# A change to a kernel

A Trainium2 kernel in raw Bass for eight cores. Each change is traced through the code before it is run; then its result is given, and at the end why.

## The inputs

From the reference program:

~~~python
D_MODEL = 1024
BATCH = 8
SEQ = 2048
DEPTH = 1
GRID_W = 64
CTX_LEN = 256
HEAD_DIM = 64
N_HEADS = 16
N_KV_HEADS = 4
GROUP = N_HEADS // N_KV_HEADS
ROPE_AXIS_DIM = HEAD_DIM // 2
ROPE_THETA = 10000.0
Q_BLOCK = 128
N_FGROUPS = 4
FGROUP_DIM = 128
N_BRANCH = 2
Q_W = N_HEADS * HEAD_DIM
KV_W = N_KV_HEADS * HEAD_DIM
F_W = N_FGROUPS * FGROUP_DIM
K_END = Q_W + KV_W
V_END = K_END + KV_W
F_END = V_END + F_W
IN_W = F_END + N_BRANCH * D_MODEL
D_FF = ((8 * D_MODEL // 3 + 255) // 256) * 256
EPS = 1e-6
kernel_name = 'hybrid_gqa_fnet_dit_layer'
def setup_inputs(seed: int = 0) -> dict:
    key = jax.random.key(seed)
    ks = jax.random.split(key, 18)
    def nrm(k, shape, scale):
        return jax.random.normal(k, shape, jnp.float32) * scale
    return {
        'x': nrm(ks[0], (BATCH, SEQ, D_MODEL), 1.0),
        'c': nrm(ks[1], (BATCH, D_MODEL), 1.0),
        'ctx': nrm(ks[2], (BATCH, CTX_LEN, D_MODEL), 1.0),
        'c_ctx': nrm(ks[3], (D_MODEL,), 1.0),
        'w_ada': nrm(ks[4], (DEPTH, D_MODEL, 6 * D_MODEL), 0.5 * D_MODEL ** -0.5),
        'b_ada': nrm(ks[5], (DEPTH, 6 * D_MODEL), 0.01),
        'g_norm_mix': 1.0 + nrm(ks[6], (DEPTH, D_MODEL), 0.1),
        'g_norm_ffn': 1.0 + nrm(ks[7], (DEPTH, D_MODEL), 0.1),
        'w_in': nrm(ks[8], (DEPTH, D_MODEL, IN_W), D_MODEL ** -0.5),
        'b_gate': nrm(ks[9], (DEPTH, N_BRANCH * D_MODEL), 0.1),
        'g_q': 1.0 + nrm(ks[10], (DEPTH, HEAD_DIM), 0.1),
        'g_k': 1.0 + nrm(ks[11], (DEPTH, HEAD_DIM), 0.1),
        'w_attn_proj': nrm(ks[12], (DEPTH, Q_W, D_MODEL), Q_W ** -0.5),
        'w_fourier_proj': nrm(ks[13], (DEPTH, F_W, D_MODEL), F_W ** -0.5),
        'w_o': nrm(ks[14], (DEPTH, D_MODEL, D_MODEL), D_MODEL ** -0.5),
        'w_gate_up': nrm(ks[15], (DEPTH, D_MODEL, 2 * D_FF), D_MODEL ** -0.5),
        'w_down': nrm(ks[16], (DEPTH, D_FF, D_MODEL), D_FF ** -0.5),
        'g_final': 1.0 + nrm(ks[17], (D_MODEL,), 0.1),
    }
~~~

## The kernel

This version passes the check below. Parts that the changes do not touch are left out, as marked.

~~~python
import numpy as np
import ml_dtypes
import concourse.bass as bass
import concourse.mybir as mybir
from concourse.bass_utils import run_bass_kernel_spmd
F32 = mybir.dt.float32
BF16 = mybir.dt.bfloat16
U8 = mybir.dt.uint8
AF = mybir.ActivationFunctionType
ALU = mybir.AluOpType
AX = mybir.AxisListType
D = 1024
S = 2048
CTX = 256
NT = S // 128
NCT = CTX // 128
NKT = NT + NCT
HD = 64
# ... lines 19 to 25 left out
class View:
    __slots__ = ("ap", "sp", "lo", "hi")
    def __init__(self, ap, sp, lo, hi):
        self.ap, self.sp, self.lo, self.hi = ap, sp, lo, hi
class _Node:
    __slots__ = ("id", "eng", "kind", "fn", "cost", "preds", "succs", "npend", "ready", "start", "finish",
                 "pos", "inc", "num", "dma", "nbytes", "is_output", "tk", "prio", "mode")
    def __init__(self, id_, eng, kind, fn, cost):
        self.id, self.eng, self.kind, self.fn, self.cost = id_, eng, kind, fn, cost
# ... lines 35 to 43 left out
        self.nbytes = 0
        self.is_output = False
        self.tk = None
# ... lines 47 to 52 left out
class Tracker:
    ENGS = ("pe", "act", "dve", "pool", "sp")
    LAT = {"pe": 390.0, "act": 190.0, "dve": 190.0, "pool": 300.0, "sp": 100.0}
# ... lines 56 to 68 left out
    def _edges(self, n, reads, writes):
        is_dma = n.kind == "dma"
        for v in reads:
            for r in self.recs[v.sp]:
                if r.lo < v.hi and v.lo < r.hi and (r.kind == "w" or (v.sp == "ps" and r.node.eng != n.eng)):
                    self._edge(r.node, n, is_dma)
        for v in writes:
            for r in self.recs[v.sp]:
# ... lines 77 to 88 left out
    def _record(self, n, reads, writes):
        for v in writes:
            lst = self.recs[v.sp]
            lst[:] = [r for r in lst if not (v.lo <= r.lo and r.hi <= v.hi)]
            lst.append(_Rec(v.lo, v.hi, "w", n))
        for v in reads:
            self.recs[v.sp].append(_Rec(v.lo, v.hi, "r", n))
# ... lines 96 to 112 left out
    def dma(self, qname, pool, out_ap, in_ap, reads=(), writes=(), is_output=False, nbytes=0):
        n = _Node(len(self.nodes), qname, "dma", None, 900.0 if qname == "pool" else 100.0)
        n.dma = (out_ap, in_ap, pool)
        n.nbytes = nbytes
# ... lines 117 to 122 left out
    def schedule(self):
        import heapq
        for n in self.nodes:
            n.npend = len(n.preds)
            for p in n.preds:
                p.succs.append(n)
        free = {e: 0.0 for e in self.ENGS}
        wait_h = {e: [] for e in self.ENGS}
# ... lines 131 to 137 stand in the diff
        remaining = len(self.nodes)
        while remaining:
            best = None
            for e in self.ENGS:
                wh, rh = wait_h[e], run_h[e]
                while wh and wh[0][0] <= free[e]:
                    _, i, nd = heapq.heappop(wh)
                    heapq.heappush(rh, (nd.prio, i, nd))
# ... lines 146 to 153 left out
            st, _, e, from_run = best
            n = None
            if e == "pe":
                top = run_h[e][0][2] if from_run else wait_h[e][0][2]
                if top.prio >= self.LOW:
                    soon = [it for it in wait_h[e][:40] if it[2].prio < self.LOW and it[0] <= st + self.AHEAD_NS]
                    if soon:
# ... lines 161 to 163 left out
                        st, _, n = it
            if n is None:
                if from_run:
                    _, _, n = heapq.heappop(run_h[e])
                else:
                    _, _, n = heapq.heappop(wait_h[e])
            if e == "pe" and n.mode != pe_mode:
                pe_mode = n.mode
                st += self.SWITCH_NS
# ... lines 173 to 181 stand in the diff
            n.pos = len(order[e])
            order[e].append(n)
            remaining -= 1
            for sc in n.succs:
                if n.kind == "dma":
                    lat = 100.0
                elif sc.eng == n.eng:
                    lat = 80.0 if sc.preds[n] else 0.0
# ... lines 190 to 199 left out
    def emit_plan(self):
        plan = {e: [] for e in self.ENGS}
        pools = {p: dict(n=k, vals=[0] * k, last=[None] * k, rr=0) for p, k in self.npools.items()}
        for e in self.ENGS:
            for n in self.order[e]:
                if n.kind == "dma":
# ... lines 206 to 210 left out
                    n.tk = (n.dma[2], si, p["vals"][si], prev)
                    p["last"][si] = n
        out_nodes = []
        for e in self.ENGS:
            seen = {}
            pl = plan[e]
            def wait_on(p):
                if p.kind == "dma":
                    pool, si, val, _ = p.tk
# ... lines 220 to 230 left out
            for n in self.order[e]:
# ... lines 232 to 234 left out
                if n.kind == "dma":
                    prev = n.tk[3]
# ... lines 237 to 242 left out
        for n in out_nodes:
            pool, si, val, _ = n.tk
            if seen.get((pool, si), -1) < val:
                seen[(pool, si)] = val
                plan["sp"].append(("wait_dma", pool, si, val))
# ... lines 248 to 254 left out
    def replay_one(self, nc, name, h, sems, dma_sems):
        for it in self.plan[name]:
# ... lines 257 to 262 left out
            else:
                n = it[1]
                if n.kind == "dma":
                    out_ap, in_ap, pool = n.dma
                    h.dma_start(out=out_ap, in_=in_ap).then_inc(dma_sems[pool][n.tk[1]], 16)
# ... lines 268 to 271 left out
def build(debug=False):
    nc = bass.Bass("TRN2", target_bir_lowering=False)
    K = Tracker()
    K.add_pool("sp", 8)
# ... lines 276 to 282 left out
    badac_d = din("b_ada_col", [128, 48])
    bada_d = din("b_ada", [6 * D])
    gcols_d = din("gcols", [128, 32])
    gq_d = din("g_q", [HD])
    gk_d = din("g_k", [HD])
    gfin_d = din("g_final", [D])
    wq_d = din("w_q", [2, 128, 4096])
    wkv_d = din("w_kv", [128, 4096])
    wf_d = din("w_f", [128, 4096])
# ... lines 292 to 295 left out
    ident_d = din("ident", [128, 128], BF16)
    ropek_d = din("rope_k", [128, NKT * 128])
    ropeq_d = din("rope_q", [4, 128, 512])
    cs_d = din("dft_cs", [128, 256], BF16)
# ... lines 300 to 306 left out
    SB = es.enter_context(nc.sbuf_tensor("SB", [128, SB_BYTES], U8))
    PS = es.enter_context(nc.psum_tensor("PS", [128, 4096], F32))
    sems = {n: es.enter_context(nc.semaphore("s_" + n)) for n in ("pe", "act", "dve", "pool", "sp")}
    dma_sems = {p: [es.enter_context(nc.semaphore("d_%s%d" % (p, i))) for i in range(8)] for p in ("sp", "pool")}
    esz = {F32: 4, BF16: 2, U8: 1}
    KB = 1024
    def sb(off, dt, shape, p0=0, p1=128):
        off = int(off)
        n = int(np.prod(shape))
        nb = n * esz[dt]
        assert off + nb <= SB_BYTES, (off, nb)
        ap = SB[p0:p1, off:off + nb].bitcast(dt)
        if len(shape) == 2:
            ap = ap.rearrange("p (a b) -> p a b", a=shape[0])
        elif len(shape) == 3:
            ap = ap.rearrange("p (a b c) -> p a b c", a=shape[0], b=shape[1])
        elif len(shape) == 4:
            ap = ap.rearrange("p (a b c d) -> p a b c d", a=shape[0], b=shape[1], c=shape[2])
        return View(ap, "sb", off, off + nb)
    def bank(b, nb=1):
        return View(PS[:, b * 512:(b + nb) * 512], "ps", b * 2048, (b + nb) * 2048)
    def bank_bf(b):
        return View(PS[:, b * 512:(b + 1) * 512].bitcast(BF16), "ps", b * 2048, (b + 1) * 2048)
    def sub(v, ap):
        return View(ap, v.sp, v.lo, v.hi)
    def rng(v, ap, elo, ehi, es_):
        return View(ap, v.sp, v.lo + elo * es_, v.lo + ehi * es_)
# ... lines 334 to 352 left out
    def mm(out, lhsT, rhs, start, stop):
        return K.op("pe", lambda h: h.matmul(out.ap, lhsT=lhsT.ap, rhs=rhs.ap, start=start, stop=stop),
                    reads=[lhsT, rhs], writes=[out], cost=max(30.0, 2.0 + 0.418 * fsz(rhs)))
    def mms(parts, mode=0, cost=None):
        def fn(h):
            for o_, l_, r_, st_, sp_ in parts:
                ins = h.matmul(o_.ap, lhsT=l_.ap, rhs=r_.ap, start=st_, stop=sp_)
            return ins
        if cost is None:
            cost = sum(max(30.0, 2.0 + 0.418 * fsz(p[2])) for p in parts)
        reads, seen = [], set()
        for p in parts:
            for v in (p[1], p[2]):
                if (v.sp, v.lo, v.hi) not in seen:
                    seen.add((v.sp, v.lo, v.hi))
                    reads.append(v)
        writes, seen = [], set()
        for p in parts:
            if (p[0].lo, p[0].hi) not in seen:
                seen.add((p[0].lo, p[0].hi))
                writes.append(p[0])
        return K.op("pe", fn, reads=reads, writes=writes, cost=cost, mode=mode)
    def half(b, h):
        lo = b * 2048
        return View(PS[h * 64:(h + 1) * 64, b * 512:(b + 1) * 512], "ps", lo, lo + 2048)
    def group(b, nk, lhs, rhs, more=False):
        for k in range(nk):
            mm(bank(b), lhs(k), rhs(k), k == 0, k == nk - 1 and not more)
    def trs(pairs, ident):
        def fn(h):
            for o_, i_ in pairs:
                ins = h.transpose(out=o_.ap, in_=i_.ap, identity=ident.ap)
            return ins
        return K.op("pe", fn, reads=[p[1] for p in pairs] + [ident], writes=[p[0] for p in pairs], cost=64.0 * len(pairs))
    def act(out, in_, func, scale=1.0, bias=None, accum=None, late=0):
        reads = flat([in_])
        kw = {}
        if isinstance(scale, View):
            reads.append(scale)
            kw["scale"] = scale.ap
        else:
            kw["scale"] = float(scale)
        if isinstance(bias, View):
            reads.append(bias)
            kw["bias"] = bias.ap
        elif bias is not None:
            kw["bias"] = float(bias)
        writes = [out]
        if accum is not None:
            writes.append(accum)
            kw["accum_out"] = accum.ap
        return K.op("act", lambda h: h.activation(out=out.ap, in_=in_.ap, func=func, **kw),
                    reads=reads, writes=writes, cost=ecost("act", in_), late=late)
    def tt(eng, out, a, b, op, per=1.04, late=0):
        return K.op(eng, lambda h: h.tensor_tensor(out=out.ap, in0=a.ap, in1=b.ap, op=op),
                    reads=[a, b], writes=[out], cost=(1600.0 if op == ALU.pow else ecost(eng, out, per)), late=late)
    def ts(eng, out, a, s1, op0, s2=None, op1=None, per=0.55, late=0):
        reads = [a]
        a1 = s1.ap if isinstance(s1, View) else float(s1)
        if isinstance(s1, View):
            reads.append(s1)
        a2 = None
        if s2 is not None:
            a2 = s2.ap if isinstance(s2, View) else float(s2)
            if isinstance(s2, View):
                reads.append(s2)
        if op1 is None:
            return K.op(eng, lambda h: h.tensor_scalar(out=out.ap, in0=a.ap, scalar1=a1, scalar2=None, op0=op0),
                        reads=reads, writes=[out], cost=ecost(eng, out, per), late=late)
        return K.op(eng, lambda h: h.tensor_scalar(out=out.ap, in0=a.ap, scalar1=a1, scalar2=a2, op0=op0, op1=op1),
                    reads=reads, writes=[out], cost=ecost(eng, out, per), late=late)
    def stt(eng, out, a, s, b, op0, op1, late=0):
        reads = [a, b]
        sa = s.ap if isinstance(s, View) else float(s)
        if isinstance(s, View):
            reads.append(s)
        return K.op(eng, lambda h: h.scalar_tensor_tensor(out=out.ap, in0=a.ap, scalar=sa, in1=b.ap, op0=op0, op1=op1),
                    reads=reads, writes=[out], cost=ecost(eng, out), late=late)
    def cp(eng, out, in_, outs=None, late=0):
        w = outs if outs is not None else [out]
        if eng == "act":
            return K.op("act", lambda h: h.copy(out=out.ap, in_=in_.ap), reads=[in_], writes=w, cost=ecost("act", in_), late=late)
        return K.op(eng, lambda h: h.tensor_copy(out=out.ap, in_=in_.ap), reads=[in_], writes=w, cost=ecost(eng, out), late=late)
# ... lines 436 to 439 left out
    def reduce_sum(out, in_):
        return K.op("dve", lambda h: h.tensor_reduce(out=out.ap, in_=in_.ap, axis=AX.X, op=ALU.add),
                    reads=[in_], writes=[out], cost=ecost("dve", in_))
    def load(dst, src_ap, q="sp", after=()):
        return K.dma(q, q, dst.ap, src_ap, reads=list(after), writes=[dst], nbytes=(dst.hi - dst.lo) * 128)
    def spill(dst, src):
        return K.dma("sp", "sp", dst.ap, src.ap, reads=[src], writes=[dst], nbytes=(src.hi - src.lo) * 128)
    def refill(dst, src):
        return K.dma("sp", "sp", dst.ap, src.ap, reads=[src], writes=[dst], nbytes=(dst.hi - dst.lo) * 128)
    def loadw(dst, src_ap, after=()):
        return K.dma("pool", "pool", dst.ap, src_ap, reads=list(after), writes=[dst], nbytes=fsz(dst) * 128 * 4)
    def store(dst_ap, src, is_output=True):
        return K.dma("sp", "sp", dst_ap, src.ap, reads=[src], is_output=is_output, nbytes=(src.hi - src.lo) * 128)
    c_o = 0
    ident = sb(c_o, BF16, (128,)); c_o += 256
    cond = sb(c_o, F32, (8, 2)); c_o += 64
    scond = sb(c_o, BF16, (8, 2)); c_o += 32
    badac = sb(c_o, F32, (48,)); c_o += 192
    gcols = sb(c_o, F32, (32,)); c_o += 128
    modraw = sb(c_o, F32, (4, 8, 2)); c_o += 256
    modc = sb(c_o, F32, (6, 8)); c_o += 192
# ... lines 461 to 463 left out
    gq_bc = sb(c_o, F32, (64,)); c_o += 256
    gk_bc = sb(c_o, F32, (64,)); c_o += 256
    cs_t = sb(c_o, BF16, (256,)); c_o += 512
    fx_t = sb(c_o, BF16, (4, 1)); c_o += 32
    ones = sb(c_o, BF16, (2, 128)); c_o += 512
    scond_bc = sb(c_o, BF16, (8, 128)); c_o += 2048
# ... lines 470 to 472 left out
    hT = sb(13.5 * KB, BF16, (4, 8, 512))
    qT = sb(45.5 * KB, BF16, (4, 8, 512))
    kT = sb(77.5 * KB, BF16, (2, NKT * 128))
    V = sb(86.5 * KB, BF16, (NKT, 256))
    NPT = 6
    PTs = [sb((95.5 + 2 * i) * KB, BF16, (1024,)) for i in range(NPT)]
    NSUM = 7
    sums = [sb((107.5 + 2 * i) * KB, BF16, (1024,)) for i in range(NSUM)]
    ptmp = sb(121.5 * KB, BF16, (1024,))
    ptmp_f = sb(121.5 * KB, F32, (512,))
    xs = sb(123.5 * KB, F32, (512,))
    rd = sb(125.5 * KB, F32, (512,))
    attnTs = [sb((127.5 + 8 * i) * KB, BF16, (8, 512)) for i in range(4)]
# ... lines 486 to 503 stand in the diff
    memset("dve", ones, 0.0)
# ... lines 505 to 515 stand in the diff
    def ada_load(s_, v, hf):
        loadw(s_, wada_d[v * 2 + hf].rearrange("p (k n) -> p k n", k=8))
    def ada_cols(s_, vi, hf, b):
        v = (0, 1, 3, 4)[vi]
        pc = bank(b)
        for cc in range(4):
            mms([(sub(pc, pc.ap[:, cc * 2:cc * 2 + 2]), sub(s_, s_.ap[:, k, cc * 128:(cc + 1) * 128]),
                  sub(scond, scond.ap[:, k, :]), k == 0, k == 7) for k in range(8)], cost=8 * 62.0)
        c0 = v * 8 + hf * 4
        tt("dve", rng(modraw, modraw.ap[:, vi, hf * 4:hf * 4 + 4, :], vi * 16 + hf * 8, vi * 16 + hf * 8 + 8, 4),
# ... lines 526 to 570 stand in the diff
        act(dst, dst, AF.Exp, scale=-0.5)
    def rstd(dst, ms, n=1):
        ts("pool", dst, ms, EPS, ALU.add)
        tt("pool", dst, dst, sub(mhalf, mhalf.ap[:, 0:n]), ALU.pow)
    def hsl(t, k):
        if t >= NT:
            o = (t - NT) * 128
            return rng(hcT, hcT.ap[:, k, o:o + 128], k * 256 + o, k * 256 + o + 128, 2)
        o = (t // 4) * 4096 + k * 512 + (t % 4) * 128
        return rng(hT, hT.ap[:, t // 4, k, (t % 4) * 128:(t % 4) * 128 + 128], o, o + 128, 2)
    def hchunk(tb, k):
        o = tb * 4096 + k * 512
        return rng(hT, hT.ap[:, tb, k, :], o, o + 512, 2)
    bank_i = [0]
    bank_set = [list(range(8))]
    def next_bank():
        b = bank_set[0][bank_i[0] % len(bank_set[0])]
# ... lines 588 to 614 stand in the diff
                m = 2
            ts("dve", v, v, rng(modc, modc.ap[:, m, k:k + 1], m * 8 + k, m * 8 + k + 1, 4), ALU.mult,
               rng(modc, modc.ap[:, m + 1, k:k + 1], m * 8 + 8 + k, m * 8 + 9 + k, 4), ALU.add, per=0.27)
# ... lines 618 to 655 stand in the diff
        cp("act", sub(qT, qT.ap[:, qb, hf * 4:hf * 4 + 4, tl * 128:(tl + 1) * 128]),
           sub(pk, pk.ap[:, 0:512].rearrange("p (c t) -> p c t", c=4)),
           outs=[rng(qT, qT.ap, o, o + 128, 2) for o in (qb * 4096 + (hf * 4 + c) * 512 + tl * 128 for c in range(4))])
    slot_i = [0]
    def wslot(shape):
        s_ = sb(slot_o[slot_i[0] % 2], BF16, shape)
        slot_i[0] += 1
        return s_
    groups = []
    def add_group(minqb, atoms, fn, need, *key):
        groups.append((minqb, atoms, fn, need) + key)
    fb = sb(143.5 * KB, F32, (2048,))
    eo = sb(135.5 * KB, F32, (2, 1024))
    FA = sb(159.5 * KB, BF16, (4, 4, 512))
    G = View(qT.ap[:, 0:2, :, :].rearrange("p q c t -> p (q c t)").rearrange("p (a b c d) -> p a b c d", a=4, b=4, c=4), "sb", qT.lo, qT.lo + 16 * KB)
    Wfs = {}
    def rev(v, lo, n):
# ... lines 673 to 679 stand in the diff
        b = next_bank()
        group(b, 8, lambda k: sub(w, w.ap[:, k, fg * 128:fg * 128 + 128]), lambda k: hchunk(tb, k))
        t0 = tb * 512
        cp("act" if tb % 2 else "dve", rng(fb, fb.ap[:, t0:t0 + 512], t0, t0 + 512, 4), bank(b))
        if tb < 3:
            return
        ev = sub(eo, eo.ap[:, 0, :])
        od = sub(eo, eo.ap[:, 1, :])
        L = 40
        tt("dve", sub(ev, ev.ap[:, 1:1024]), sub(fb, fb.ap[:, 1:1024]), rev(fb, 2047, 1023), ALU.add, late=L)
        tt("dve", sub(od, od.ap[:, 1:1024]), sub(fb, fb.ap[:, 1:1024]), rev(fb, 2047, 1023), ALU.subtract, late=L)
        far = lambda a: rng(FA, FA.ap[:, fg, a, :], (fg * 4 + a) * 512, (fg * 4 + a + 1) * 512, 2)
        f0, f1 = sub(fb, fb.ap[:, 0:1]), sub(fb, fb.ap[:, 1024:1025])
        tt("dve", sub(far(0), FA.ap[:, fg, 0, 0:1]), f0, f1, ALU.add, late=L)
        tt("dve", sub(far(1), FA.ap[:, fg, 1, 0:1]), f0, f1, ALU.subtract, late=L)
        tt("dve", sub(far(0), FA.ap[:, fg, 0, 1:512]), sub(ev, ev.ap[:, 1:512]), rev(ev, 1023, 511), ALU.add, late=L)
        tt("dve", sub(far(1), FA.ap[:, fg, 1, 1:512]), sub(ev, ev.ap[:, 1:512]), rev(ev, 1023, 511), ALU.subtract, late=L)
        tt("dve", sub(far(2), FA.ap[:, fg, 2, 1:512]), sub(od, od.ap[:, 1:512]), rev(od, 1023, 511), ALU.subtract, late=L)
        tt("dve", sub(far(3), FA.ap[:, fg, 3, 1:512]), sub(od, od.ap[:, 1:512]), rev(od, 1023, 511), ALU.add, late=L)
        cp("dve", sub(far(3), FA.ap[:, fg, 3, 0:1]), sub(od, od.ap[:, 512:513]), late=L)
        memset("dve", sub(far(2), FA.ap[:, fg, 2, 0:1]), 0.0)
        cp("dve", rng(fx_t, fx_t.ap[:, fg, :], fg, fg + 1, 2), sub(ev, ev.ap[:, 512:513]), late=L)
    DF = {}
    def dft_load():
        tabs = []
        for i in range(2):
            s_ = sb((175.5 + 8 * i) * KB, BF16, (2, 4, 512))
            tabs.append(s_)
            for j in range(2):
                load(rng(s_, s_.ap[:, j, :, :], j * 2048, j * 2048 + 2048, 2), dftl_d[i * 2 + j].rearrange("p (a b) -> p a b", a=4))
        t1 = tabs[1].lo
        DF["tab"] = lambda a, lt: rng(tabs[a // 2], tabs[a // 2].ap[:, a % 2, lt, :], (a % 2) * 2048 + lt * 512,
# ... lines 712 to 715 left out
        load(DF["alt"], alt_d)
        load(DF["altc"], altc_d)
    def dft_ch(fg):
        for a in range(4):
            pg = bank(next_bank())
            cs_a = sub(cs_t, cs_t.ap[:, (a // 2) * 128:(a // 2) * 128 + 128])
            mms([(sub(pg, pg.ap[:, lt * 128:(lt + 1) * 128]),
                  rng(FA, FA.ap[:, fg, a, lt * 128:(lt + 1) * 128], (fg * 4 + a) * 512, (fg * 4 + a + 1) * 512, 2),
                  cs_a, True, True) for lt in range(4)])
            cp("act" if a % 2 else "dve", rng(G, G.ap[:, fg, a, :, :].rearrange("p a c -> p (a c)"),
                                              (fg * 4 + a) * 512, (fg * 4 + a + 1) * 512, 2), pg)
        pgx = bank(next_bank())
        GX = DF["GX"]
        mm(sub(pgx, pgx.ap[0:1, 0:128]), rng(fx_t, fx_t.ap[:, fg, :], fg, fg + 1, 2), sub(cs_t, cs_t.ap[:, 0:128]), True, True)
        cp("dve", rng(GX, GX.ap[:, fg, :], fg * 128, fg * 128 + 128, 2), sub(pgx, pgx.ap[0:1, 0:128]))
    def dft_pos(fg):
        ga = lambda a, lt: rng(G, G.ap[:, fg, a, lt, :], (fg * 4 + a) * 512, (fg * 4 + a + 1) * 512, 2)
        tab, alt, altc, GX = DF["tab"], DF["alt"], DF["altc"], DF["GX"]
# ... lines 734 to 737 left out
        for h in range(2):
            qh = dtmp[h]
            b = next_bank()
            group(b, 4, lambda k: ga(2 + h, k), lambda k: tab(2 + h, k))
            cp("act", qh, bank(b))
            b = next_bank()
            group(b, 4, lambda k: ga(h, k), lambda k: tab(h, k), more=h == 0)
            if h == 0:
                mm(bank(b), gx, alt, False, True)
            pp = bank(b)
            tt("dve", sub(yv, y2[:, 0:512, h]), pp, qh, ALU.subtract)
            if h == 0:
                tt("dve", sub(yv, yrev(2046, 511)), sub(pp, pp.ap[:, 1:512]), sub(qh, qh.ap[:, 1:512]), ALU.add)
            else:
                tt("dve", sub(yv, yrev(2047, 512)), pp, qh, ALU.add)
        px = bank(next_bank())
        mms([(sub(px, px.ap[:, 0:1]), ga(0, lt), sub(altc, altc.ap[:, 0:1]), lt == 0, False) for lt in range(4)]
            + [(sub(px, px.ap[:, 0:1]), gx, sub(alt, alt.ap[:, 0:1]), False, True)])
        cp("dve", sub(yv, YT.ap[:, fg, 1024:1025]), sub(px, px.ap[:, 0:1]))
# ... lines 757 to 766 left out
    def mix_load(jp):
        s_ = wslot((28, 256))
        loadw(s_, wmix_d[jp].rearrange("p (k n) -> p k n", k=28))
        Wm[wm_n[0] % 4] = s_
# ... lines 771 to 777 left out
    def mix_group(tb, j, part, ld=True):
# ... lines 779 to 783 left out
        b = next_bank()
# ... lines 785 to 788 left out
        if part in (0, 2):
            group(b, 8, lhs, lambda k: hchunk(tb, k))
            jb = j + (8 if part == 2 else 0)
            act(tF if part else tA, bank(b), AF.Tanh, scale=0.5, bias=rng(bgate, bgate.ap[:, jb:jb + 1], jb, jb + 1, 4))
        elif part == 1:
            group(b, 8, lhs, lambda k: at_v(tb, k))
            stt("dve", tA, tA, 1.0, bank(b), ALU.add, ALU.mult)
        else:
            group(b, 4, lhs, lambda k: yt_v(k, tb))
            stt("dve", tF, tF, 1.0, bank(b), ALU.add, ALU.mult)
            tt("dve", mt_v(tb, j), tA, tF, ALU.add, late=10)
# ... lines 800 to 810 left out
    def ada_late_cols(vi, hf):
        s_ = ada_next()
        ada_cols(s_, vi, hf, next_bank())
        if (vi, hf) == (3, 1):
            stt("dve", mcol(4), sub(modraw, modraw.ap[:, 3, :, 0]), 1.0, gffn, ALU.add, ALU.mult)
            cp("dve", mcol(5), sub(modraw, modraw.ap[:, 2, :, 0]))
    def ada_late_rows(gt, v, hf):
        g_half = rng(gt, gt.ap[:, hf * 512:(hf + 1) * 512], hf * 512, hf * 512 + 512, 4)
        load(g_half, bada_d[v * 1024 + hf * 512:v * 1024 + hf * 512 + 512].partition_broadcast(128))
        s_ = ada_next()
        pb = bank(next_bank())
        for k in range(8):
            mm(pb, sub(scond_bc, scond_bc.ap[:, k, :]), sub(s_, s_.ap[:, k, :]), k == 0, k == 7)
        tt("dve", g_half, pb, g_half, ALU.add)
        if v == 2:
            ts("dve", g_half, g_half, 0.5, ALU.mult)
    def Q_groups(qb):
        for hf in range(2):
            for tl in range(4):
                if qb == 2:
                    add_group(1, 10, late_ada.pop(0), 286)
                    add_group(1, 0, ada_prefetch, 286)
                add_group(max(qb - 1, 0), 9, lambda t=qb * 4 + tl, hf=hf: Qhalf(t, hf), 144 * qb - 2)
# ... lines 834 to 841 left out
    add_group(1, 0, lambda: load_tabq(2), N0)
    add_group(1, 0, ada_prefetch, N0)
    Q_groups(2)
    add_group(2, 0, lambda: load_tabq(3), N1)
# ... lines 846 to 858 left out
    def emit_group():
        _, atoms, fn = groups.pop(0)[:3]
# ... lines 861 to 873 left out
    steps = [(qb, c, kt) for qb, c in units for kt in range(NKT)]
    def s_bank(n):
        return bank((n % 2) * 2, 2)
    def qk(n):
# ... lines 878 to 881 left out
        for kc in range(2):
            for h in range(2):
                o = p * NKT * 128 + kt * 128 + kc * 64
                l_ = rng(kT, kT.ap[h * 64:(h + 1) * 64, p, kt * 128 + kc * 64:kt * 128 + kc * 64 + 64], o, o + 64, 2)
                r_ = rng(qT, qT.ap[h * 64:(h + 1) * 64, qb, c, :], qb * 4096 + c * 512, qb * 4096 + c * 512 + 512, 2)
                lo = (b0 + h) * 2048
                o_ = View(PS[kc * 64:kc * 64 + 64, (b0 + h) * 512:(b0 + h + 1) * 512], "ps", lo, lo + 2048)
                parts.append((o_, l_, r_, True, True))
        mms(parts, mode=1, cost=216.0)
    def av(n):
# ... lines 892 to 895 left out
        for r in range(2):
            for h in range(2):
                hd = 2 * p + h
                l_ = rng(V, V.ap[r * 64:(r + 1) * 64, kt, hd * 64:hd * 64 + 64], kt * 256, kt * 256 + 256, 2)
                parts.append((half(4 + r, h), l_, sub(pt, pt.ap[r * 64:(r + 1) * 64, h * 512:(h + 1) * 512]),
                              kt == 0, kt == NKT - 1))
        mms(parts, mode=1, cost=216.0)
    sum_i = [0]
    cur = {}
    def pair_add(n):
# ... lines 906 to 910 left out
        if i % 2 == 0:
# ... lines 912 to 914 left out
            tt("dve", slot, a, b, ALU.add, per=0.52)
        else:
            slot = cur["sums"][-1]
            tt("dve", ptmp, a, b, ALU.add, per=0.52)
            tt("dve", slot, slot, ptmp, ALU.add, per=0.52)
    def finish_unit(qb, c):
        cp("dve", xs, bank(4), late=-30)
        tt("dve", xs, xs, bank(5), ALU.add, late=-30)
        ss = cur["sums"]
        b = next_bank()
        K.level = 1
        for i, s_ in enumerate(ss):
            for h in range(2):
                mm(bank(b), sub(ones, ones.ap[:, h, :]), sub(s_, s_.ap[:, h * 512:(h + 1) * 512]),
                   i == 0 and h == 0, i == len(ss) - 1 and h == 1)
        K.level = 0
        cp("dve", rd, bank(b))
# ... lines 932 to 936 left out
        tt("dve", rng(at, at.ap[:, c, :], c * 512, c * 512 + 512, 2), xs, rd, ALU.mult, late=L)
        credit[0] -= 10
    def step(n):
        qb, c, kt = steps[n]
        pt = PTs[n % NPT]
        act(pt, s_bank(n), AF.Exp)
        if n + 2 < len(steps):
            qk(n + 2)
        if kt % 2 == 1:
            av(n - 1)
# ... lines 947 to 967 stand in the diff
    for n in range(len(steps)):
        qb, c, kt = steps[n]
        drain(n)
        step(n)
        if kt == NKT - 1:
            finish_unit(qb, c)
        give(qb, RATE)
    K.level = 3
    bank_set[0] = list(range(8))
    rest = [g[4] for g in groups if len(g) > 4]
    while rest and rest[0][2]:
        mix_group(*rest.pop(0), False)
# ... lines 980 to 989 left out
    for idx, jp in enumerate(seq):
# ... lines 991 to 993 left out
        if idx == 1:
            loadw(Wo, wo_d.rearrange("p (k n) -> p k n", k=8), after=[mt_v(3, 2 * seq[0] + 1)])
        if idx == 2:
            for t in range(4):
                load(xb4[t], x_d[t * 128:(t + 1) * 128, :], after=[mt_v(3, 2 * seq[1] + 1)])
# ... lines 999 to 1003 left out
    while groups:
        groups.pop(0)[2]()
# ... lines 1006 to 1014 left out
    def load_pair(pr, after=()):
        sl = wgu_slots[pr % 2]
        loadw(sl, wgu_d[pr].rearrange("p (k a n) -> p k a n", k=8, a=2), after=after)
    def E1a(t):
        xb = xb4[t % 4]
        if t >= 4:
            load(xb, x_d[t * 128:(t + 1) * 128, :])
        tb, tl = t // 4, t % 4
        m = MTs[tb]
        for nb in range(2):
            po = bank(next_bank())
            for j in range(8):
                mm(po, rng(m, m.ap[:, j, tl * 128:(tl + 1) * 128], j * 512 + tl * 128, j * 512 + tl * 128 + 128, 2),
                   rng(Wo, Wo.ap[:, j, nb * 512:(nb + 1) * 512], j * 1024 + nb * 512, j * 1024 + nb * 512 + 512, 2), j == 0, j == 7)
            tmh = rng(tmpf, tmpf.ap[:, nb * 512:(nb + 1) * 512], nb * 512, nb * 512 + 512, 4)
            tt("dve", tmh, po, rng(GTm, GTm.ap[:, nb * 512:(nb + 1) * 512], nb * 512, nb * 512 + 512, 4), ALU.mult)
            xh = rng(xb, xb.ap[:, nb * 512:(nb + 1) * 512], nb * 512, nb * 512 + 512, 4)
            tt("dve", xh, tmh, xh, ALU.add)
        spill(x1_dv(t), xb)
        c0 = 64 + (t % 4) * 2
        act(junke, xb, AF.Square, scale=1.0 / 32.0, accum=st_v(c0))
        rstd(st_v(c0 + 1), st_v(c0))
        xn = xne[t % 2]
        act(xn, xb, AF.Copy, scale=st_v(c0 + 1))
    def E1b(t):
        tb, tl = t // 4, t % 4
        m = MTs[tb]
        xn = xne[t % 2]
        pT = bank_bf(next_bank())
        trs([(sub(pT, pT.ap[:, k * 128:(k + 1) * 128]), sub(xn, xn.ap[:, k * 128:(k + 1) * 128])) for k in range(8)], ident)
        hv = lambda k: rng(m, m.ap[:, k, tl * 128:(tl + 1) * 128], k * 512 + tl * 128, k * 512 + tl * 128 + 128, 2)
        cp("act", sub(m, m.ap[:, :, tl * 128:(tl + 1) * 128]), sub(pT, pT.ap.rearrange("p (k t) -> p k t", k=8)),
           outs=[hv(k) for k in range(8)])
        for k in range(8):
            ts("dve", hv(k), hv(k), rng(modc, modc.ap[:, 4, k:k + 1], 32 + k, 33 + k, 4), ALU.mult,
               rng(modc, modc.ap[:, 5, k:k + 1], 40 + k, 41 + k, 4), ALU.add, per=0.27)
    for t in range(NT + 1):
        if t < NT:
# ... lines 1053 to 1055 left out
        if t in (4, 8):
            load_pair(t // 4 - 1, after=[mt_v(0, 0) if t == 4 else mt_v(1, 0)])
    gfin = sb(GTm.lo, F32, (1024,))
    junk2 = sb(scond_bc.lo, BF16, (1024,))
    load(gfin, gfin_d.partition_broadcast(128))
    wdn_v = wdn_d.rearrange("p (k n) -> p k n", k=NFF)
    def load_wd(c, after):
        if c < 2:
            w = Wds[0]
            loadw(rng(w, w.ap[:, c * 8:(c + 1) * 8, :], c * 8192, (c + 1) * 8192, 2), wdn_v[:, c * 8:(c + 1) * 8, :], after=after)
        else:
            loadw(Wds[1], wdn_v[:, 16:22, :], after=after)
# ... lines 1068 to 1070 left out
    def act_i(i, c0, c1):
        return rng(acts[i], acts[i].ap[:, c0:c1], c0, c1, 2)
    for pr in range(NFF // 2):
        sl = wgu_slots[pr % 2]
        for a in range(2):
            i = pr * 2 + a
            for tq in range(4):
                pg_, pu_ = bank(next_bank()), bank(next_bank())
                rhs4 = lambda k: mt_v(tq, k)
                for k in range(8):
                    mm(pg_, sub(sl, sl.ap[:, k, 0, a * 128:a * 128 + 128]), rhs4(k), k == 0, k == 7)
                for k in range(8):
                    mm(pu_, sub(sl, sl.ap[:, k, 1, a * 128:a * 128 + 128]), rhs4(k), k == 0, k == 7)
                sgi = sg[tq % 2]
                act(sgi, pg_, AF.Silu)
                tt("dve", act_i(i, tq * 512, tq * 512 + 512), pu_, sgi, ALU.mult)
# ... lines 1087 to 1092 left out
    for t in range(NT):
        x1t = x1b[t % 4]
        refill(x1t, x1_dv(t))
        for nb in range(2):
            pd = bank(next_bank())
            for ii in range(NFF):
                mm(pd, act_i(ii, t * 128, (t + 1) * 128),
                   wd_v(ii, nb), ii == 0, ii == NFF - 1)
            tmh = tm2[(t * 2 + nb) % 4]
            tt("dve", tmh, pd, rng(GTf, GTf.ap[:, nb * 512:(nb + 1) * 512], nb * 512, nb * 512 + 512, 4), ALU.mult)
            x1h = rng(x1t, x1t.ap[:, nb * 512:(nb + 1) * 512], nb * 512, nb * 512 + 512, 4)
            tt("dve", x1h, tmh, x1h, ALU.add)
        c0 = 80 + (t % 4) * 2
        act(junk2, x1t, AF.Square, scale=1.0 / 32.0, accum=st_v(c0))
# ... lines 1107 to 1111 left out
    with nc.Block() as block:
# ... lines 1113 to 1125 left out
        def _(h):
            K.replay_one(nc, "sp", h, sems, dma_sems)
# ... lines 1128 to 1130 left out
def _consts():
# ... lines 1132 to 1142 left out
    rope = np.zeros((NKT, 128, 2, 64), np.float32)
# ... lines 1144 to 1164 left out
def _prep(inputs):
    f = lambda a: np.ascontiguousarray(np.asarray(a, dtype=np.float32))
    cst = _consts()
    pk = lambda w: np.ascontiguousarray(w.reshape(-1, 128, w.shape[1]).transpose(1, 0, 2)).reshape(128, -1)
# ... lines 1169 to 1219 left out
~~~

## The check

Each version is built for the chip and then run in the instruction-level simulator with its race detector on. The run must end, and the outputs must be finite and agree with the reference within bounds. A version can fail by a data race, a semaphore race, a deadlock, NaN or inf, wrong values, a read of memory that it has not written, or a refusal by the build. The simulator fills memory that was never written with NaN and refuses most reads of bytes that still belong to an earlier tile. The race detector takes semaphore waits and drains, with what follows from them, as order. Queue order serves between TensorE's matmuls and transposes, except in the row-tile case below; on another engine it does not order a compute instruction's write after an earlier compute instruction's read, whatever the distance. It also counts as data races, when nothing orders them, two engines on one PSUM bank and 32-partition quadrant, reads included; two matmuls from different row tiles of one tiling mode into one bank and quadrant; and two Pool instructions in which different Q7 cores both read or both write the same 16 partitions, the cores being counted from each operand's start partition. A wait on an engine's compute instruction covers its earlier compute instructions. Most reads of SBUF or PSUM bytes last written under another tensor's name are refused, padding included.

## Change 1, to the kernel above

~~~diff
--- before.py
+++ after.py
@@ -131,7 +131,8 @@
         run_h = {e: [] for e in self.ENGS}
         order = {e: [] for e in self.ENGS}
         pe_mode = 0
-        dma_free = 0.0
+        dma_free = {"sp": 0.0, "pool": 0.0}
+        rate = {"sp": 150.0, "pool": 220.0}
         for n in self.nodes:
             if n.npend == 0:
                 heapq.heappush(wait_h[n.eng], (0.0, n.id, n))
@@ -173,9 +174,9 @@
             n.start = st
             free[e] = st + n.cost
             if n.kind == "dma":
-                t_begin = max(st + 1500.0, dma_free)
-                t_end = t_begin + n.nbytes / 220.0
-                dma_free = t_end
+                t_begin = max(st + 1500.0, dma_free[e])
+                t_end = t_begin + n.nbytes / rate[e]
+                dma_free[e] = t_end
                 n.finish = t_end + 800.0
             else:
                 n.finish = st + n.cost
@@ -486,18 +487,13 @@
     YT = sb(159.5 * KB, BF16, (4, 2048))
     slot_o = [175.5 * KB, 189.5 * KB]
     dtmp = [sb((203.5 + 2 * i) * KB, F32, (512,)) for i in range(2)]
-    qsq = [sb(151.5 * KB, F32, (512,))]
-    qu = [sb(153.5 * KB, F32, (512,))]
-    qw = [sb(155.5 * KB, F32, (512,))]
-    qr = [sb(157.5 * KB, BF16, (512,))]
+    qsq = [sb(o * KB, F32, (512,)) for o in (151.5, 143.5)]
+    qu = [sb(o * KB, F32, (512,)) for o in (153.5, 145.5)]
+    qw = [sb(o * KB, F32, (512,)) for o in (155.5, 147.5)]
+    qr = [sb(o * KB, BF16, (512,)) for o in (157.5, 149.5)]
+    XN_DVE, EV_DVE = 12, 0
     tabqs = [sb((199.5 + 2 * i) * KB, F32, (4, 2, 64)) for i in range(2)]
     load(cond, cond_d.rearrange("p (a b) -> p a b", a=8))
-    load(badac, badac_d)
-    load(gcols, gcols_d)
-    load(ident, ident_d)
-    load(gq_bc, gq_d.partition_broadcast(128))
-    load(gk_bc, gk_d.partition_broadcast(128))
-    load(cs_t, cs_d)
     memset("dve", mhalf, -0.5)
     memset("dve", eps_t, EPS)
     eps_col = sub(eps_t, eps_t.ap[:, 0:1])
@@ -505,11 +501,9 @@
     for h in range(2):
         memset("dve", sub(ones, ones.ap[:, h, h * 64:h * 64 + 64]), 1.0)
     act(scond, cond, AF.Silu)
-    cp("dve", scond_bc, sub(scond, scond.ap[:, :, 0:1].to_broadcast([128, 8, 128])))
     gmix = sub(gcols, gcols.ap[:, 0:8])
     gffn = sub(gcols, gcols.ap[:, 8:16])
     bgate = sub(gcols, gcols.ap[:, 16:32])
-    ts("dve", bgate, bgate, 0.5, ALU.mult)
     ada_slots = [sb(o * KB, BF16, (8, 512)) for o in (127.5, 135.5, 143.5, 151.5)]
     Wkv = sb(159.5 * KB, BF16, (8, 512))
     Wq = [sb((175.5 + 8 * i) * KB, BF16, (8, 512)) for i in range(2)]
@@ -526,45 +520,48 @@
            sub(pc, pc.ap[:, 0:8].rearrange("p (c n) -> p c n", c=4)),
            sub(badac, badac.ap[:, c0:c0 + 4].unsqueeze(2).to_broadcast([128, 4, 2])), ALU.add)
     mcol = lambda i: rng(modc, modc.ap[:, i, :], i * 8, i * 8 + 8, 4)
-    xr = [sb(o * KB, F32, (1024,)) for o in (95.5, 99.5, 103.5, 107.5, 127.5, 131.5)]
+    xr = [sb((53.5 + 4 * i) * KB, F32, (1024,)) for i in range(6)] + [sb((95.5 + 4 * i) * KB, F32, (1024,)) for i in range(4)]
     xnb = [sb((111.5 + 2 * i) * KB, BF16, (1024,)) for i in range(2)]
     junk = sb(115.5 * KB, BF16, (1024,))
     tabk = sb(117.5 * KB, F32, (NKT, 2, 64))
-    hcT = sb(136 * KB, BF16, (8, 256))
-    ksq = [sb((142 + 3.5 * i) * KB, F32, (256,)) for i in range(2)]
-    ku = [sb((143 + 3.5 * i) * KB, F32, (256,)) for i in range(2)]
-    kw_ = [sb((144 + 3.5 * i) * KB, F32, (256,)) for i in range(2)]
-    kr = [sb((145 + 3.5 * i) * KB, BF16, (256,)) for i in range(2)]
+    hcT = sb(167.5 * KB, BF16, (8, 256))
+    ksq = [sb((127.5 + 7 * i) * KB, F32, (512,)) for i in range(2)]
+    ku = [sb((129.5 + 7 * i) * KB, F32, (512,)) for i in range(2)]
+    kw_ = [sb((131.5 + 7 * i) * KB, F32, (512,)) for i in range(2)]
+    kr = [sb((133.5 + 7 * i) * KB, BF16, (512,)) for i in range(2)]
     def xsrc(t):
         return x_d[t * 128:(t + 1) * 128, :] if t < NT else ctx_d[(t - NT) * 128:(t - NT + 1) * 128, :]
     def xload(t):
-        load(xr[t % 6], xsrc(t), after=[modc] if t >= 4 else [])
-    for t in range(4):
+        load(xr[t % 10], xsrc(t))
+    xload(0)
+    xload(1)
+    load(ident, ident_d)
+    load(badac, badac_d)
+    load(gcols, gcols_d)
+    xload(2)
+    xload(3)
+    load(gk_bc, gk_d.partition_broadcast(128))
+    for t in range(4, 6):
         xload(t)
+    load(tabk, ropek_d.rearrange("p (a b c) -> p a b c", a=NKT, b=2))
+    for t in range(6, 10):
+        xload(t)
+    load(gq_bc, gq_d.partition_broadcast(128))
+    load(cs_t, cs_d)
     ada_seq = ((1, 0), (1, 1), (0, 0), (0, 1))
     for i in range(4):
         ada_load(ada_slots[i], (0, 1)[ada_seq[i][0]], ada_seq[i][1])
     loadw(Wkv, wkv_d.rearrange("p (k n) -> p k n", k=8))
-    for i in range(4):
-        ada_cols(ada_slots[i], ada_seq[i][0], ada_seq[i][1], 4 + i % 2)
-    load(tabk, ropek_d.rearrange("p (a b c) -> p a b c", a=NKT, b=2))
-    for j, (raw, i) in enumerate(((1, 0), (1, 1))):
-        stt("dve", mcol(2 * j), sub(modraw, modraw.ap[:, 1, :, j]), 1.0, gmix, ALU.add, ALU.mult)
-        cp("dve", mcol(2 * j + 1), sub(modraw, modraw.ap[:, 0, :, j]))
-    for t in range(4, 6):
-        xload(t)
-    for i in range(2):
-        loadw(Wq[i], wq_d[i].rearrange("p (k n) -> p k n", k=8), after=[modc])
+    ts("dve", bgate, bgate, 0.5, ALU.mult)
     gk_b = sub(gk_bc, gk_bc.ap.unsqueeze(1).to_broadcast([128, NKT * 2, 64]))
     tabk3 = sub(tabk, tabk.ap.rearrange("p a b c -> p (a b) c"))
     tt("dve", tabk3, tabk3, gk_b, ALU.mult)
+    cp("dve", scond_bc, sub(scond, scond.ap[:, :, 0:1].to_broadcast([128, 8, 128])))
     def load_tabq(qb):
         tq = tabqs[qb % 2]
         load(tq, ropeq_d[qb].rearrange("p (a b c) -> p a b c", a=4, b=2))
         t3 = sub(tq, tq.ap.rearrange("p a b c -> p (a b) c"))
         stt("dve", t3, t3, 0.125, sub(gq_bc, gq_bc.ap.unsqueeze(1).to_broadcast([128, 8, 64])), ALU.mult, ALU.mult)
-    load_tabq(0)
-    load_tabq(1)
     st_v = lambda a, n=1: rng(stats, stats.ap[:, a:a + n], a, a + n, 4)
     def rstd_act(dst, ms, n=1):
         act(dst, ms, AF.Ln, bias=eps_col)
@@ -588,27 +585,33 @@
         bank_i[0] += 1
         return b
     def P1(t):
-        xb = xr[t % 6]
-        if t >= 6:
-            xload(t)
-        c0 = (t % 4) * 2
-        act(junk, xb, AF.Square, scale=1.0 / 32.0, accum=st_v(c0))
-        rstd_act(st_v(c0 + 1), st_v(c0))
-        xn = xnb[t % 2]
-        act(xn, xb, AF.Copy, scale=st_v(c0 + 1))
-        pT = bank_bf(next_bank())
-        trs([(sub(pT, pT.ap[:, k * 128:(k + 1) * 128]), sub(xn, xn.ap[:, k * 128:(k + 1) * 128])) for k in range(8)], ident)
-        outs = [hsl(t, k) for k in range(8)]
-        if t < NT:
-            dst = sub(hT, hT.ap[:, t // 4, :, (t % 4) * 128:(t % 4) * 128 + 128])
-        else:
-            dst = sub(hcT, hcT.ap[:, :, (t - NT) * 128:(t - NT + 1) * 128])
-        cp("act", dst, sub(pT, pT.ap.rearrange("p (k t) -> p k t", k=8)), outs=outs)
+        c0 = 96 + ((t // 2) % 4) * 4
+        for i in range(2):
+            if t + i >= 10:
+                xload(t + i)
+        for i in range(2):
+            act(junk, xr[(t + i) % 10], AF.Square, scale=1.0 / 32.0, accum=st_v(c0 + i))
+        rstd_act(st_v(c0 + 2, 2), st_v(c0, 2), 2)
+        for i in range(2):
+            xb, xn = xr[(t + i) % 10], xnb[i]
+            if t + i < XN_DVE:
+                ts("dve", xn, xb, st_v(c0 + 2 + i), ALU.mult)
+            else:
+                act(xn, xb, AF.Copy, scale=st_v(c0 + 2 + i))
+            pT = bank_bf(next_bank())
+            trs([(sub(pT, pT.ap[:, k * 128:(k + 1) * 128]), sub(xn, xn.ap[:, k * 128:(k + 1) * 128])) for k in range(8)], ident)
+            outs = [hsl(t + i, k) for k in range(8)]
+            tl = (t + i) % 4
+            if t < NT:
+                dst = sub(hT, hT.ap[:, t // 4, :, tl * 128:tl * 128 + 128])
+            else:
+                dst = sub(hcT, hcT.ap[:, :, tl * 128:(tl + 1) * 128])
+            cp("act" if t + i >= EV_DVE else "dve", dst, sub(pT, pT.ap.rearrange("p (k t) -> p k t", k=8)), outs=outs)
     def MOD(t):
         for k in range(8):
             if t < NT:
-                o = (t // 4) * 4096 + k * 512 + (t % 4) * 128
-                v = rng(hT, hT.ap[:, t // 4, k, (t % 4) * 128:(t % 4) * 128 + 256], o, o + 256, 2)
+                o = (t // 4) * 4096 + k * 512
+                v = rng(hT, hT.ap[:, t // 4, k, :], o, o + 512, 2)
                 m = 0
             else:
                 v = rng(hcT, hcT.ap[:, k, :], k * 256, k * 256 + 256, 2)
@@ -618,38 +621,46 @@
     def swapped(v, nh):
         a = v.ap
         return sub(v, bass.AP(a.tensor, a[:, 32:33].offset, [list(a.ap[0]), [64, nh], [-32, 2], [1, 32]]))
-    def rope(pv, nh, sq, u, w, outb, tab, tabv, ss, rs):
-        h3 = lambda v: sub(v, v.ap.rearrange("p (h d) -> p h d", h=nh))
-        h4 = lambda v: sub(v, v.ap.rearrange("p (h a d) -> p h a d", h=nh, a=2))
+    def rope(pv, sq, u, w, outb, tab, tabv, ss, rs, split):
+        h3 = lambda v: sub(v, v.ap.rearrange("p (h d) -> p h d", h=8))
+        h4 = lambda v: sub(v, v.ap.rearrange("p (h a d) -> p h a d", h=8, a=2))
+        if split:
+            hs = lambda v: sub(v, v.ap.rearrange("p (t h d) -> p t h d", t=2, h=4))
+            tb_ = lambda a: sub(tabv, tab(a).unsqueeze(2).to_broadcast([128, 2, 4, 64]))
+        else:
+            hs = h3
+            tb_ = lambda a: sub(tabv, tab(a).unsqueeze(1).to_broadcast([128, 8, 64]))
         act(sq, pv, AF.Square, scale=0.125)
-        tt("dve", h3(u), h3(pv), sub(tabv, tab(0).unsqueeze(1).to_broadcast([128, nh, 64])), ALU.mult)
-        tt("dve", h3(w), h3(pv), sub(tabv, tab(1).unsqueeze(1).to_broadcast([128, nh, 64])), ALU.mult)
+        tt("dve", hs(u), hs(pv), tb_(0), ALU.mult)
+        tt("dve", hs(w), hs(pv), tb_(1), ALU.mult)
         reduce_sum(ss, h3(sq))
-        rstd_act(rs, ss, nh)
-        tt("dve", h4(u), h4(u), swapped(w, nh), ALU.add)
-        tt("dve", h3(outb), h3(u), sub(rs, rs.ap.unsqueeze(2).to_broadcast([128, nh, 64])), ALU.mult)
+        rstd_act(rs, ss, 8)
+        tt("dve", h4(u), h4(u), swapped(w, 8), ALU.add)
+        tt("dve", h3(outb), h3(u), sub(rs, rs.ap.unsqueeze(2).to_broadcast([128, 8, 64])), ALU.mult)
     def KV(t):
-        pkv = bank(next_bank())
-        for k in range(8):
-            mm(pkv, hsl(t, k), sub(Wkv, Wkv.ap[:, k, :]), k == 0, k == 7)
-        i = t % 2
-        tk = rng(tabk, tabk.ap[:, t, :, :], t * 128, t * 128 + 128, 4)
-        rope(sub(pkv, pkv.ap[:, 0:256]), 4, ksq[i], ku[i], kw_[i], kr[i], lambda a: tk.ap[:, a, :], tk,
-             st_v(8 + i * 8, 4), st_v(12 + i * 8, 4))
-        cp("act", rng(V, V.ap[:, t, :], t * 256, t * 256 + 256, 2), sub(pkv, pkv.ap[:, 256:512]))
+        bk, bv = next_bank(), next_bank()
+        for i in range(2):
+            for kv, b in enumerate((bk, bv)):
+                o_ = sub(bank(b), PS[:, b * 512 + i * 256:b * 512 + i * 256 + 256])
+                mms([(o_, hsl(t + i, k), sub(Wkv, Wkv.ap[:, k, kv * 256:kv * 256 + 256]), k == 0, k == 7) for k in range(8)])
+        j = (t // 2) % 2
+        tk = rng(tabk, tabk.ap[:, t:t + 2, :, :], t * 128, t * 128 + 256, 4)
+        rope(bank(bk), ksq[j], ku[j], kw_[j], kr[j], lambda a: tk.ap[:, :, a, :], tk, st_v(112 + j * 16, 8), st_v(120 + j * 16, 8), True)
+        cp("act", rng(V, V.ap[:, t:t + 2, :], t * 256, t * 256 + 512, 2), sub(bank(bv), bank(bv).ap.rearrange("p (t n) -> p t n", t=2)))
         pk = bank_bf(next_bank())
-        trs([(sub(pk, pk.ap[:, p * 128:(p + 1) * 128]), sub(kr[i], kr[i].ap[:, p * 128:(p + 1) * 128])) for p in range(2)], ident)
-        cp("dve", sub(kT, kT.ap[:, :, t * 128:(t + 1) * 128]), sub(pk, pk.ap[:, 0:256].rearrange("p (a t) -> p a t", a=2)),
-           outs=[rng(kT, kT.ap, p * NKT * 128 + t * 128, p * NKT * 128 + t * 128 + 128, 2) for p in range(2)])
+        trs([(sub(pk, pk.ap[:, p * 256 + i * 128:p * 256 + i * 128 + 128]),
+              sub(kr[j], kr[j].ap[:, i * 256 + p * 128:i * 256 + p * 128 + 128])) for i in range(2) for p in range(2)], ident)
+        cp("dve", sub(kT, kT.ap[:, :, t * 128:(t + 2) * 128]), sub(pk, pk.ap[:, 0:512].rearrange("p (a t) -> p a t", a=2)),
+           outs=[rng(kT, kT.ap, p * NKT * 128 + t * 128, p * NKT * 128 + t * 128 + 256, 2) for p in range(2)])
     qi = [0]
     def Qhalf(t, hf):
-        i = 0
+        i = qi[0] % len(qsq)
         qi[0] += 1
         b = next_bank()
         group(b, 8, lambda k: hsl(t, k), lambda k: sub(Wq[hf], Wq[hf].ap[:, k, :]))
         tb_ = tabqs[(t // 4) % 2]
         tq = rng(tb_, tb_.ap[:, t % 4, :, :], (t % 4) * 128, (t % 4) * 128 + 128, 4)
-        rope(bank(b), 8, qsq[i], qu[i], qw[i], qr[i], lambda a: tq.ap[:, a, :], tq, st_v(24 + i * 16, 8), st_v(32 + i * 16, 8))
+        rope(bank(b), qsq[i], qu[i], qw[i], qr[i], lambda a: tq.ap[:, a, :], tq, st_v(24 + i * 16, 8), st_v(32 + i * 16, 8), False)
         pk = bank_bf(next_bank())
         trs([(sub(pk, pk.ap[:, c * 128:(c + 1) * 128]), sub(qr[i], qr[i].ap[:, c * 128:(c + 1) * 128])) for c in range(4)], ident)
         qb, tl = t // 4, t % 4
@@ -673,7 +684,7 @@
         return sub(v, bass.AP(v.ap.tensor, v.ap[:, lo:lo + 1].offset, [list(v.ap.ap[0]), [-1, n]]))
     def load_f():
         s_ = sb(191.5 * KB, BF16, (8, 512))
-        loadw(s_, wf_d.rearrange("p (k n) -> p k n", k=8))
+        loadw(s_, wf_d.rearrange("p (k n) -> p k n", k=8), after=[Wq[1]])
         Wfs["w"] = s_
     def F_blk(fg, tb):
         w = Wfs["w"]
@@ -947,21 +958,34 @@
             av(n)
             pair_add(n)
     RATE = 1.6
-    for t in range(4):
-        P1(t)
-    MOD(0)
-    MOD(2)
-    for t in range(4):
-        KV(t)
-        Qhalf(t, 0)
-    for t in range(4, NKT, 2):
-        P1(t)
-        P1(t + 1)
-        MOD(t)
-        KV(t)
-        KV(t + 1)
+    for t0 in range(0, NKT, 4):
+        P1(t0)
+        if t0 < NT:
+            P1(t0 + 2)
+        if t0 == 0:
+            for i in range(4):
+                ada_cols(ada_slots[i], ada_seq[i][0], ada_seq[i][1], next_bank())
+                if i == 1:
+                    for j in range(2):
+                        stt("dve", mcol(2 * j), sub(modraw, modraw.ap[:, 1, :, j]), 1.0, gmix, ALU.add, ALU.mult)
+            for j in range(2):
+                cp("dve", mcol(2 * j + 1), sub(modraw, modraw.ap[:, 0, :, j]))
+        MOD(t0)
+        if t0 == 8:
+            load_tabq(0)
+            load_tabq(1)
+            for i in range(2):
+                loadw(Wq[i], wq_d[i].rearrange("p (k n) -> p k n", k=8), after=[xr[1]])
+        KV(t0)
+        if t0 < NT:
+            KV(t0 + 2)
+        if t0 == 12:
+            for t in range(4):
+                Qhalf(t, 0)
     for t in range(4):
         Qhalf(t, 1)
+    for l_ in (qsq, qu, qw, qr):
+        l_.pop()
     qk(0)
     qk(1)
     bank_set[0] = [6, 7]
~~~

### Trace

1. The diff, in order.
 - `schedule`: `dma_free` becomes a dict over "sp" and "pool", with a `rate` per queue.
 - Q scratch `qsq/qu/qw/qr` gets a second set at 143.5–150.5 KB; `XN_DVE, EV_DVE = 12, 0`.
 - The small loads, the `bgate` scaling and `scond_bc` move later.
 - `xr` becomes ten slots, six at 53.5–77.5 KB and four at 95.5–111.5 KB. `hcT` goes to 167.5 KB. K scratch widens to 512 columns at 127.5–141.5 KB.
 - The load order is rewritten; `ada_cols`, the modulation columns, Wq and `load_tabq` move into the main loop.
 - `P1`, `MOD`, `rope` and `KV` work on tile pairs or fours; stats columns 96–143 are new.
 - `Qhalf` alternates scratch sets; `load_f` gains an `after`.
 - The prologue loop runs in steps of four, then pops the second Q set.

2. Scheduler keys. `dma_free[e]` and `rate[e]` need e to be "sp" or "pool". `load`, `loadw`, `spill`, `refill` and `store` pass only those names, and `dma_sems` holds only those two. The numbers change only predicted times. Orders are still built by releasing a node after its predecessors, so a changed order cannot form a cycle by itself.

3. SBUF map. `qT` is 45.5–77.5 KB with 8 KB per qb. The first `Qhalf` calls, for t=0..3, write qb 0, 45.5–53.5 KB, which ends exactly where `xr[0]` starts. `xr[6..9]` end at 111.5, `xnb` at 115.5, `junk` at 117.5, and `tabk` (18·128·4 = 9216 bytes) at 126.5. K scratch set 0 is 127.5–134.5, set 1 134.5–141.5. `hcT` is 167.5–171.5, between Wkv's end at 167.5 and Wq's start at 175.5. K scratch lies over `ada_slots[0]` and `[1]`, Q scratch over `[2]` and `[3]`. Everything is one tensor `SB`, so no change of tensor name arises, and each View that `sb` makes carries the true byte range that `_edges` compares. Does K scratch get written before `ada_cols` has read its slots? Those reads are emitted at t0=0 before `KV(0)`, with the whole slot as their range, so the write meets them in the tracker.

4. First-write check on moved loads. `cond` loads before `act(scond, cond, AF.Silu)`. `gcols` loads before the moved `ts("dve", bgate, ...)`; `gk_bc` and `tabk` load before the `tabk3` multiply. `badac` loads before `ada_cols`, `ident` before the first `trs`, `gq_bc` before `load_tabq(0)` at t0=8. `scond_bc` follows `scond`. None is read unwritten.

5. Modulation. Trips i=0,1 are `(1,0)` and `(1,1)`, filling `modraw[:,1]` in full; then `mcol(0)` and `mcol(2)` are formed from it. Trips 2,3 fill `modraw[:,0]`, and `mcol(1)`, `mcol(3)` follow. `MOD(0)` comes after all four. `mcol(2)` and `mcol(3)` serve the context with m=2. Order closes.

6. `P1`, by hand. t=0: c0=96, sums of squares in 96 and 97, `rstd_act(st_v(98,2), st_v(96,2), 2)`, then `xn` on DVE from columns 98 and 99. The scalar is fp32 `[128,1]`, `xb` fp32, `xn` bf16 in SBUF; legal for `tensor_scalar`. t=10: `xload(10)`, `xload(11)` refill `xr[0]`, `xr[1]`, last read by ACT and DVE in `P1(0)`; both reads are recorded. t=12: `xn` moves to ACT; its slot was written by DVE and read by PE, tracked by range. t=16: `xr[6]`, `xr[7]`, tl = 0 and 1, `hcT` columns 0–255. c0 cycles 96, 100, 104, 108, so columns end at 111.

7. `MOD`. t0=0,4,8,12 covers `hT.ap[:, t//4, k, :]`, 512 columns, after both `P1` calls of the four tiles. t0=16 takes `hcT`. The in-place operands coincide exactly.

8. `KV` in PSUM. Banks bk and bv each receive two groups at columns 0–255 and 256–511. Does the second `start=True` damage the first group? The Trainium skill's PSUM page says `first_mm` clears bits over the bank, not data, so only an open accumulation would suffer. Each group is one `mms` op of eight matmuls closed at k=7, so no group of the bank is open when the other starts. Both declare the whole bank, so readers wait for both.

9. `rope` with split. K columns are i·256 + h·64, so `(t h d)` with t=2, h=4 matches. `tab(a)` is `[128,2,64]`, unsqueezed at 2 and broadcast to `[128,2,4,64]`: three free dimensions, as many as `h4(u)` and `swapped` use. Only one tensor input is in PSUM. ACT Square and two DVE reads share bank bk; the clause `v.sp == "ps" and r.node.eng != n.eng` orders reads across engines. `reduce_sum` gives 8 values, heads in (t,h) order, matching `rs`.

10. K transposes. For i,p the input is `kr` columns i·256+p·128 and the output p·256+i·128; the copy reads 512 columns as (2, 256) into `kT[:, :, t*128:(t+2)*128]`. i=1, p=0: input 256–383, output 128–255, token tile t+1 of pair 0. Correct. V's copy is `[128,2,256]` both sides, with a range of 512 elements.

11. Stats width. The new top column is 112+16+8+7 = 143. The allocation is in left-out lines. By bytes, the printed constants come to 1120 before the gap and 3616 after it; two 4 KB gate rows, if allocated there, give 12928 of 13824, so 576 bytes for 144 columns would fit. The printed lines show no overrun, and this stays a residual doubt.

12. Q scratch. Eight prologue calls alternate i=0,1, with statistics 24–39 and 40–55, apart from 64–71, 80–87 and 96 on. After the pops `len(qsq)` is 1, so later groups use set 0 and `fb` at 143.5–151.5 takes over set 1's bytes with tracked edges. Wq is loaded at t0=8, before the first `Qhalf` at t0=12; `after=[xr[1]]` waits for `xload(11)`, which waits on early reads. `load_f`'s `after` adds at most one more edge backwards.

13. Weighing. No printed line leaves an access unordered, a byte unread-before-write or a layout wrong. The riskiest new access is the pair of groups sharing each K or V bank, closed by the atomic `mms` groups and whole-bank ranges. The stats width is the one unseen point. The forecast is that the version passes.

Verdict before the run: it passes the check (chance of passing: 86 in 100).

### Result

The version passed the check.

## Why change 1 passed

A near version read memory that it had not written, or went out of bounds:

~~~text
RuntimeError: Attempt to read data for sbuf tensor SB (id: 6) accessed memory that's uninitialized
~~~

From that version to this one:

~~~diff
--- before.py
+++ after.py
@@ -963,4 +963,12 @@
         if t0 < NT:
             P1(t0 + 2)
+        if t0 == 0:
+            for i in range(4):
+                ada_cols(ada_slots[i], ada_seq[i][0], ada_seq[i][1], next_bank())
+                if i == 1:
+                    for j in range(2):
+                        stt("dve", mcol(2 * j), sub(modraw, modraw.ap[:, 1, :, j]), 1.0, gmix, ALU.add, ALU.mult)
+            for j in range(2):
+                cp("dve", mcol(2 * j + 1), sub(modraw, modraw.ap[:, 0, :, j]))
         MOD(t0)
         if t0 == 8:
~~~

The easiest break is the moved modulation. `MOD` multiplies and adds with scalars from `modc`: m=0 takes `mcol(0)` and `mcol(1)` for the image tiles, m=2 takes `mcol(2)` and `mcol(3)` for the context. The old prologue wrote these before the loop. This change removes that code, so the new writer must be emitted before `MOD(t0)` in the first trip.

It is: under `if t0 == 0:` four `ada_cols` calls fill `modraw`. After the trip i=1, both halves of `modraw[:, 1]` exist and the `stt` lines form `mcol(0)` and `mcol(2)`. After trip 3 the `cp` lines form `mcol(1)` and `mcol(3)`. Only then comes `MOD(0)`. The tracker adds an edge only to records already made, so emission order decides which writer a read waits for.

The near version differs only by lacking this block. There nothing printed writes `mcol(0)` to `mcol(3)` before `MOD(0)`, and the run stopped with "accessed memory that's uninitialized" on tensor SB. The likely reader is the `ts` in `MOD(0)`; the message names only the tensor. The rule comes from the check: most reads of SBUF that was never written are refused, and here the scalar read of such a `ts` is.

The shared K and V banks hold because each group is one closed `mms` op, as step 8 says.

On a chip. No chip run of this version is shown, and a pass in the simulator leaves that open.

The trace in hindsight. Step 5 decided it: it ran the four `ada_cols` trips, matched each `mcol` with its `modraw` half and put them ahead of `MOD(0)`, which is the order the near version lacks. Step 13 instead ranked the shared PSUM banks as riskiest; step 8 closes those soundly.

Step 11 rested on left-out lines and a guess about where the gate rows lie; its sums recount (1120 + 3616 + 8192 = 12928, leaving 896 of 13824, enough for 576). The pass settles that the `stats` columns up to 143 build and run without a refusal, though not how wide the allocation is.

To carry over. When a rewritten prologue moves the code that computes per-column scalars, find for each scalar column its writer under the new loop and confirm that it is emitted before the first trip's read, since this tracker orders a read only after writes already recorded.
